# Layer-0 output projection: earlier pre-accumulation, a reordered prefetch plan, and a split last-head sub-norm tail

A Trainium2 kernel in Tile, reviewed for correctness before it was run.

## The reference

~~~python
import math
import jax, jax.numpy as jnp
from jax import lax
import numpy as np
D_MODEL = 1024
BATCH = 1
SEQ = 1024
DEPTH = 2
N_MIXERS = 2
RMS_EPS = 1e-6
ROPE_THETA = 10000.0
Q_BLOCK = 128
MAX_POS_OFFSET = 4096
DA_HEADS = 8
DA_QK_DIM = 64
DA_V_DIM = 2 * DA_QK_DIM
DA_WIDTH = DA_HEADS * DA_V_DIM
MLA_HEADS = 8
MLA_Q_LORA = 384
MLA_KV_LORA = 256
MLA_NOPE = 128
MLA_ROPE = 64
MLA_V = 128
MLA_WIDTH = MLA_HEADS * MLA_V
MLA_IN = MLA_Q_LORA + MLA_KV_LORA + MLA_ROPE + MLA_WIDTH
kernel_name = "hybrid_diffattn_mla_adaln_encoder"
def _rmsnorm(x, g):
    xf = x.astype(jnp.float32)
    y = xf * lax.rsqrt(jnp.mean(xf * xf, axis=-1, keepdims=True) + RMS_EPS)
    return (y * g.astype(jnp.float32)).astype(x.dtype)
def _rope(x, positions):
    d = x.shape[-1]
    half = d // 2
    inv = ROPE_THETA ** (-jnp.arange(half, dtype=jnp.float32) / half)
    ang = positions.astype(jnp.float32)[..., None] * inv
    cos = jnp.cos(ang)[:, :, None, :]
    sin = jnp.sin(ang)[:, :, None, :]
    xf = x.astype(jnp.float32)
    x1, x2 = xf[..., :half], xf[..., half:]
    out = jnp.concatenate([x1 * cos - x2 * sin, x2 * cos + x1 * sin], axis=-1)
    return out.astype(x.dtype)
def _to_blocks(t):
    b, s = t.shape[:2]
    t = t.reshape((b, s // Q_BLOCK, Q_BLOCK) + t.shape[2:])
    return jnp.moveaxis(t, 1, 0)
def _from_blocks(t):
    t = jnp.moveaxis(t, 0, 1)
    return t.reshape((t.shape[0], t.shape[1] * t.shape[2]) + t.shape[3:])
def _lambda_init(layer_idx):
    return 0.8 - 0.6 * math.exp(-0.3 * layer_idx)
def _modulation(c, ada_w, ada_b):
    mod = jax.nn.silu(c) @ ada_w + ada_b
    shift, scale, gate = jnp.split(mod[:, None, :], 3, axis=-1)
    return shift, scale, gate
def _diff_attention(h, positions, w_in, lam_q1, lam_k1, lam_q2, lam_k2, subln_g, w_out, lambda_init):
    b, s, _ = h.shape
    proj = h @ w_in
    q, k, v, z = jnp.split(proj, [DA_WIDTH, 2 * DA_WIDTH, 3 * DA_WIDTH], axis=-1)
    q = _rope(q.reshape(b, s, 2 * DA_HEADS, DA_QK_DIM), positions)
    k = _rope(k.reshape(b, s, 2 * DA_HEADS, DA_QK_DIM), positions)
    q = q.reshape(b, s, DA_HEADS, 2, DA_QK_DIM)
    k = k.reshape(b, s, DA_HEADS, 2, DA_QK_DIM)
    v = v.reshape(b, s, DA_HEADS, DA_V_DIM)
    f32 = jnp.float32
    lam = (jnp.exp(jnp.sum(lam_q1.astype(f32) * lam_k1.astype(f32)))
           - jnp.exp(jnp.sum(lam_q2.astype(f32) * lam_k2.astype(f32))) + lambda_init)
    scale = DA_QK_DIM ** -0.5
    def block(qb):
        sc = jnp.einsum('bqhcd,bkhcd->bhcqk', qb, k, preferred_element_type=f32) * scale
        p = jax.nn.softmax(sc, axis=-1)
        p = p[:, :, 0] - lam * p[:, :, 1]
        return jnp.einsum('bhqk,bkhd->bqhd', p.astype(v.dtype), v)
    o = _from_blocks(lax.map(block, _to_blocks(q)))
    o = _rmsnorm(o, subln_g) * (1.0 - lambda_init)
    o = o.reshape(b, s, DA_WIDTH) * jax.nn.silu(z)
    return o @ w_out
def _mla(h, positions, w_in, q_a_norm_g, w_q_b, kv_a_norm_g, w_kv_b, w_out):
    b, s, _ = h.shape
    proj = h @ w_in
    q_a, c_kv, k_pe, z = jnp.split(
        proj, [MLA_Q_LORA, MLA_Q_LORA + MLA_KV_LORA, MLA_Q_LORA + MLA_KV_LORA + MLA_ROPE], axis=-1)
    q = (_rmsnorm(q_a, q_a_norm_g) @ w_q_b).reshape(b, s, MLA_HEADS, MLA_NOPE + MLA_ROPE)
    q_nope = q[..., :MLA_NOPE]
    q_pe = _rope(q[..., MLA_NOPE:], positions)
    k_pe = _rope(k_pe[:, :, None, :], positions)[:, :, 0]
    kv = (_rmsnorm(c_kv, kv_a_norm_g) @ w_kv_b).reshape(b, s, MLA_HEADS, MLA_NOPE + MLA_V)
    k_nope, v = kv[..., :MLA_NOPE], kv[..., MLA_NOPE:]
    scale = (MLA_NOPE + MLA_ROPE) ** -0.5
    f32 = jnp.float32
    def block(args):
        qn, qp = args
        sc = (jnp.einsum('bqhd,bkhd->bhqk', qn, k_nope, preferred_element_type=f32)
              + jnp.einsum('bqhr,bkr->bhqk', qp, k_pe, preferred_element_type=f32)) * scale
        p = jax.nn.softmax(sc, axis=-1)
        return jnp.einsum('bhqk,bkhd->bqhd', p.astype(v.dtype), v)
    o = _from_blocks(lax.map(block, (_to_blocks(q_nope), _to_blocks(q_pe))))
    o = o.reshape(b, s, MLA_WIDTH) * jax.nn.silu(z)
    return o @ w_out
def setup_inputs(seed: int = 0) -> dict:
    key = jax.random.key(seed)
    ks = jax.random.split(key, 24)
    f32 = jnp.float32
    nrm = lambda k, shape, fan_in: jax.random.normal(k, shape, f32) * (fan_in ** -0.5)
    gain = lambda k, n: 1.0 + 0.02 * jax.random.normal(k, (n,), f32)
    D = D_MODEL
    x = jax.random.normal(ks[0], (BATCH, SEQ, D), f32)
    c = jax.random.normal(ks[1], (BATCH, D), f32)
    offs = jax.random.randint(ks[2], (BATCH, 1), 0, MAX_POS_OFFSET, dtype=jnp.int32)
    positions = offs + jnp.arange(SEQ, dtype=jnp.int32)[None, :]
    return {
        "x": x,
        "c": c,
        "positions": positions,
        "ada_w0": nrm(ks[3], (D, 3 * D), D),
        "ada_b0": 0.02 * jax.random.normal(ks[4], (3 * D,), f32),
        "norm_g0": gain(ks[5], D),
        "w_in0": nrm(ks[6], (D, 4 * DA_WIDTH), D),
        "lam_q1": 0.1 * jax.random.normal(ks[7], (DA_QK_DIM,), f32),
        "lam_k1": 0.1 * jax.random.normal(ks[8], (DA_QK_DIM,), f32),
        "lam_q2": 0.1 * jax.random.normal(ks[9], (DA_QK_DIM,), f32),
        "lam_k2": 0.1 * jax.random.normal(ks[10], (DA_QK_DIM,), f32),
        "subln_g": gain(ks[11], DA_V_DIM),
        "w_out0": nrm(ks[12], (DA_WIDTH, D), DA_WIDTH),
        "ada_w1": nrm(ks[13], (D, 3 * D), D),
        "ada_b1": 0.02 * jax.random.normal(ks[14], (3 * D,), f32),
        "norm_g1": gain(ks[15], D),
        "w_in1": nrm(ks[16], (D, MLA_IN), D),
        "q_a_norm_g": gain(ks[17], MLA_Q_LORA),
        "w_q_b": nrm(ks[18], (MLA_Q_LORA, MLA_HEADS * (MLA_NOPE + MLA_ROPE)), MLA_Q_LORA),
        "kv_a_norm_g": gain(ks[19], MLA_KV_LORA),
        "w_kv_b": nrm(ks[20], (MLA_KV_LORA, MLA_HEADS * (MLA_NOPE + MLA_V)), MLA_KV_LORA),
        "w_out1": nrm(ks[21], (MLA_WIDTH, D), MLA_WIDTH),
        "final_norm_g": gain(ks[22], D),
    }
def reference(x, c, positions,
              ada_w0, ada_b0, norm_g0, w_in0, lam_q1, lam_k1, lam_q2, lam_k2, subln_g, w_out0,
              ada_w1, ada_b1, norm_g1, w_in1, q_a_norm_g, w_q_b, kv_a_norm_g, w_kv_b, w_out1,
              final_norm_g):
    ada_w = (ada_w0, ada_w1)
    ada_b = (ada_b0, ada_b1)
    norm_g = (norm_g0, norm_g1)
    for i in range(DEPTH):
        shift, scale, gate = _modulation(c, ada_w[i], ada_b[i])
        h = _rmsnorm(x, norm_g[i]) * (1.0 + scale) + shift
        if i % N_MIXERS == 0:
            y = _diff_attention(h, positions, w_in0, lam_q1, lam_k1, lam_q2, lam_k2,
                                subln_g, w_out0, _lambda_init(i))
        else:
            y = _mla(h, positions, w_in1, q_a_norm_g, w_q_b, kv_a_norm_g, w_kv_b, w_out1)
        x = x + gate * y
    return _rmsnorm(x, final_norm_g)
_drawn_inputs = setup_inputs
def setup_inputs(seed=0):
    import zlib
    import numpy as np
    out = dict(_drawn_inputs(seed))
    spreads = {}
    factors = {'ada_b0': 2.765,
     'norm_g0': 6.017,
     'lam_q1': 200.0,
     'lam_k1': 64.0,
     'lam_q2': 8.0,
     'lam_k2': 8.0,
     'subln_g': 6.983,
     'ada_b1': 4.924,
     'norm_g1': 8.0,
     'q_a_norm_g': 8.0,
     'kv_a_norm_g': 8.0,
     'final_norm_g': 19.962}
    for name, (base, spread) in spreads.items():
        noise = np.random.default_rng([zlib.crc32(name.encode()), seed]).standard_normal(out[name].shape)
        drawn = base * np.exp(spread * noise) if base else spread * noise
        out[name] = __import__('jax').numpy.asarray(drawn.astype(out[name].dtype))
    for name, factor in factors.items():
        out[name] = (out[name] * factor).astype(out[name].dtype)
    return out
~~~

## The kernel before

This version passed the check below.

Parts that the change does not touch are left out, as marked.

~~~python
import math
from contextlib import ExitStack, nullcontext
import numpy as np
import concourse.bass as bass
import concourse.tile as tile
from concourse import mybir
from concourse._compat import with_exitstack
from concourse.masks import make_identity
F32 = mybir.dt.float32
F32R = mybir.dt.float32r
I32 = mybir.dt.int32
BF16 = mybir.dt.bfloat16
AF = mybir.ActivationFunctionType
ALU = mybir.AluOpType
AX = mybir.AxisListType
PSUM = bass.MemoryType.PSUM
DRAM = bass.MemoryType.DRAM
P = 128
D = 1024
T = 1024
NT = T // P
KT = D // P
HF = 512
NH = 8
QL = 384
KVL = 256
EPS = 1e-6
_W = [("norm_g0", KT), ("ada_bsh0", KT), ("ada_bsc0", KT), ("norm_g1", KT), ("ada_bsh1", KT),
      ("ada_bsc1", KT), ("subln_g", 1), ("q_a_norm_g", 3), ("kv_a_norm_g", 2), ("inv", 1), ("ada_bg0", KT), ("ada_bg1", KT)]
VEC, NVEC = {}, 0
# ... lines 31 to 33 left out
DEF = 7
ROT = 3
# ... lines 36 to 41 left out
Z_PRE = 16
V_LATE = 6
MODS = (2, 2, 2, 2, 3, 2, 0, 0)
QA_V = 16
V_IN = 4
V1_AT = ((2, 4), (3, 4), (0, 6), (0, 6))
OT1_AT = 5
NORM_AT = 4
PRE0 = (0, 0, 0, 0, 0, 0, 1, 1, 1, 2, 1)
PRE1 = (0, 0, 1, 0, 0, 0, 1, 1, 1, 1, 0)
PLAN1 = (1, 0, 3, 6, 2, 5, 9, 4, 8, 7)
OW0 = (3, 4)
OP0 = (6, 4)
OW1 = (2, 4)
OP1 = (12, 4)
LAST = [(((0, 1, 2, 3), 0, HF),), (((0, 1), 0, HF), ((2,), 0, HF), ((3,), 0, 256), ((3,), 256, HF))]
Z_LAST = 4
FILL7 = ((0, 1, 1, 1, 1, 0),) * 4
G_WAIT = 3
G_LATE = 3
G1_AT = 7
VB = (2, 5)
WV1 = 6
ADA_B = 6
WARM_X = (4, 6, 6, 10)
WARM_H = 12
WARM_C = 32
X1_AT = 6
HL_V = (0, 1)
SPLIT_AT = 4
SWAP_AT = 2
PV_AT = 6
FACTOR_AT = (1, 3, 3)
Q_CHUNK = 6
HOLD = 5
SIN_AT = 1
SKEW1 = 3
X_ACT0 = (0, 2)
X_CUT = 256
FIN_LAG = 1
SKEW = 1
GUARD = 2.0 ** 40
FMAX = 3.4028e38
# ... lines 85 to 90 left out
def trunk(ctx: ExitStack, tc: tile.TileContext, A, out):
    nc = tc.nc
    SP, PE, V, S, G = nc.sync, nc.tensor, nc.vector, nc.scalar, nc.gpsimd
    def pool(stack, name, bufs=1, side="left", space=None):
        kw = dict(name=name, bufs=bufs, reuse_waits="tile")
        if space is not None:
            kw["space"] = space
            if space == DRAM:
                kw.pop("reuse_waits")
        else:
            kw["side"] = side
        return stack.enter_context(tc.tile_pool(**kw))
# ... lines 103 to 106 left out
    NB = {}
# ... lines 108 to 116 left out
    def bank(tag, name, shape=None):
        nonlocal turn
        if tag == "acc":
            turn += 1
            if (turn - 1) % (2 + NB.get("accx", 0)) < 2:
                return psa.tile([P, HF], F32, name=name, tag="acc", bufs=2)
            tag = "accx"
        return ps.tile(shape or [P, HF], F32, name=name, tag=tag, bufs=NB[tag])
    dr = pool(ctx, "dr", bufs=1, space=DRAM)
    wst = pool(ctx, "wst", side="right")
    vS = [[dr.tile([4, 2, P, 2, 4, P], F32, name=f"vS{l}_{f}") for f in range(2)] for l in range(2)]
    oS = [dr.tile([NH, 2, 2, P, HF], F32, name=f"oS{l}") for l in range(2)]
    x1S = dr.tile([NT, P, D], F32, name="x1S")
    zS = dr.tile([NH, 2, P, HF], F32, name="zS")
    gateS = [dr.tile([D], F32, name=f"gateS{l}") for l in range(2)]
    ident = const.tile([P, P], F32, name="ident")
    make_identity(nc, ident)
    ones = const.tile([P, P], F32, name="ones")
    V.memset(ones, 1.0)
    cosT = const.tile([P, T], F32, name="cosT")
    sinT = const.tile([P, T], F32, name="sinT")
    vec = const.tile([P, NVEC], F32, name="vec")
# ... lines 139 to 143 left out
    for l in range(2):
        a_ = const.tile([P, KT], F32, name=f"moda{l}")
        b_ = const.tile([P, KT], F32, name=f"modb{l}")
        mods.append((part(f"norm_g{l}"), part(f"ada_bsh{l}"), part(f"ada_bsc{l}"), a_, b_))
    g8 = const.tile([P, 1], F32, name="g8")
    V.tensor_scalar(g8, part("subln_g"), 0.5 * (1.0 - LAM0) * math.sqrt(P) / GUARD, None, op0=ALU.mult)
    qag, kvg, inv = part("q_a_norm_g"), part("kv_a_norm_g"), part("inv")
    neglam = const.tile([P, 1], F32, name="neglam")
    mhalf = const.tile([P, 4], F32, name="mhalf")
    V.memset(mhalf, -0.5)
    def rsqrt(w, n):
        y = sm.tile([P, n], F32, name="rq_y")
        G.tensor_tensor(out=y, in0=w, in1=mhalf[:, :n], op=ALU.pow)
        return y
    def rsqrt8k(w):
        y, u = sm.tile([P, 1], F32, name="rq_y"), sm.tile([P, 1], F32, name="rq_t")
# ... lines 160 to 183 left out
    def fetch_strip(srcs, nks, held=None):
        raws = []
        for src, nk in zip(srcs, nks):
            raw = wst.tile([P, HF], F32, name="wraw", tag="wraw", bufs=2)
            if held is None:
                SP.dma_start(raw[:, : nk * P], src)
            else:
# ... lines 191 to 200 left out
    def split_raw(raw, nk, wp=None, pair_of=None, lo_on=None):
# ... lines 202 to 205 left out
        else:
            h_ = (wp or wst).tile([P, HF], F32R, name="wh", tag="whl", bufs=4 if wp else 6)
            l_ = (wp or wst).tile([P, HF], F32R, name="wl", tag="whl", bufs=4 if wp else 6)
# ... lines 209 to 218 left out
    def strip_half(w, rhs, half):
        hi, lo = w
        acc = bank("acc", "acc")
        n = len(hi)
        for k in range(n):
# ... lines 224 to 226 left out
    def gen_half(w, rhs, half, consume):
        hi, lo = w
        n = len(hi)
        for k in range(n):
            if k == 0:
                acc = bank("acc", "acc")
            rh, rl = rhs[k][half]
            gen_half.last = mm3(acc, hi[k], lo[k], rh, rl, k == 0, k == n - 1)
# ... lines 235 to 237 left out
    def gen_strips(items, w=None):
        w = w or split_strip(items[0][0]())
        raws = items[1][0]()
        for i, (_, rhs, consume) in enumerate(items):
            nxt = ([], [])
            at = [0, 5][: len(raws)]
            for half in range(2):
                for k, _ in enumerate(gen_half(w, rhs, half, lambda acc, half=half, consume=consume: consume(acc, half))):
                    if half == 1 and k in at:
                        for a, b in zip(nxt, split_raw(*raws.pop(0))):
                            a += b
                        if not raws and i + 2 < len(items):
# ... lines 250 to 277 left out
    def rope(rp, acc, half, scale, eng=G):
        cs = slice(half * HF, half * HF + HF)
        raw = rp.tile([P, HF], F32, name="rp_raw", tag="rp", bufs=6)
        sw = rp.tile([P, HF], F32, name="rp_sw", tag="rp", bufs=6)
        r = rp.tile([P, HF], F32, name="rp_r", tag="rp", bufs=6)
# ... lines 283 to 319 left out
    def store_v(l, sp, acc, tt, fh, tag="vst", bufs=None):
        v = sp.tile([P, 2, HF], F32R, name="v_hl", tag=tag, bufs=bufs or VB[l])
# ... lines 322 to 328 left out
    def load_v(vp, l, h, ths=range(2)):
        vt = []
        for th in ths:
            t = vp.tile([P, 2, 4, P], F32R, name="vt", tag="vt", bufs=3)
# ... lines 333 to 348 left out
    def alloc_pt(ap_):
        pth = [ap_.tile([P, 4, 2 * P], F32R, name="pth", tag="pt", bufs=8 if ap_ is not a0b else 6) for _ in range(2)]
        ptl = [ap_.tile([P, 4, 2 * P], F32R, name="ptl", tag="pt", bufs=8 if ap_ is not a0b else 6) for _ in range(2)]
        return pth, ptl
    def softmax_part(ap_, s_ps, zs, bufs=3):
        nm = sm.tile([P, 1], F32, name="nm")
        mk["V"] = V.reduce_max(nm, s_ps, axis=AX.X, negate=True).ins
        e = ap_.tile([P, T], F32, name="e", tag="e", bufs=bufs) if ap_ else s_ps
# ... lines 357 to 361 left out
    def bcast_rows(sp, y, tag, bufs):
        d_ = dr.tile([HF], F32, name="bc_d", tag="bcd", bufs=4)
        SP.dma_start(d_.rearrange("(p t) -> p t", p=P), y)
        b = sp.tile([P, HF], F32, name="bc_s", tag=tag, bufs=bufs)
# ... lines 366 to 369 left out
    def mod_load(src, mp, nb, tag="ada"):
        w = mp.tile([P, D], F32, name="ada", tag=tag, bufs=nb)
        SP.dma_start(w, src)
        return w
    def load_c(pl):
        c1 = pl.tile([P, D], F32, name="c1", tag="xt", bufs=6)
        SP.dma_start(c1[0:1, :], A["c"])
        return c1
    def spread_c(pl, c1):
        th = pl.tile([P, D], F32, name="cth", tag="xt", bufs=6)
# ... lines 380 to 394 left out
    def gen_gate(l, load, c2):
        gcol = sm.tile([P, KT], F32, name="gcol", tag="gcol", bufs=1)
# ... lines 397 to 422 left out
    def h_chunk(l, xn4, k, dst, hp, sub=G, wide=False, act=False, f32=None):
# ... lines 424 to 434 left out
        tmp = f32.rearrange("p (j q) -> p j q", j=4) if f32 is not None else hp.tile([P, n, P], F32, name="h32", tag="h32", bufs=2)
# ... lines 436 to 443 left out
    h0 = [[(Hp.tile([P, HF], F32R, name=f"h0h{k}_{f}"), Hp.tile([P, HF], F32R, name=f"h0l{k}_{f}")) for f in range(2)] for k in range(KT)]
# ... lines 445 to 450 left out
    def load_x(half):
        xs = []
        for j in range(4):
            if half == 1 and j > 1:
                xs.append([wp.tile([P, HF], F32, name="xth", tag="rp", bufs=6) for _ in range(2)])
            else:
                xs.append([p1.tile([P, D], F32, name="xt", tag="xt", bufs=6)])
# ... lines 458 to 461 left out
    def sq_x(xs, on_act=range(4), ss=None):
        if ss is None:
            ss = sm.tile([P, 4], F32, name="xss")[:, : len(xs)]
        for j, x_ in enumerate(xs):
            for i, piece in enumerate(x_):
                dst = ss[:, j : j + 1] if i == 0 else sm.tile([P, 1], F32, name="xs2")
                if j in on_act:
                    junk = p1.tile([P, D], BF16, name="junk", tag="junk", bufs=1)
                    with tc.issue_after(silu[0]):
                        S.activation(junk[:, : piece.shape[1]], piece, AF.Square, accum_out=dst)
                else:
                    junk = p1.tile([P, D], BF16, name="junk2", tag="h32", bufs=2)
# ... lines 474 to 478 left out
    def fetch_wv(src):
        raw = p1b.tile([P, HF], F32, name="wvr", tag="wvr", bufs=2)
# ... lines 481 to 484 left out
    def split_wv(raw, eng=G):
        h_ = p1b.tile([P, HF], F32R, name="wvh", tag="wv", bufs=16)
        l_ = p1b.tile([P, HF], F32R, name="wvl", tag="wv", bufs=16)
# ... lines 488 to 493 left out
    nil = sm.tile([P, 1], F32, name="nil")
# ... lines 495 to 507 left out
    c2 = p1b.tile([P, D], F32, name="c2")
    y0 = [inv_rms(sq_x(xs0[:3], X_ACT0), 3)]
    ss3 = [sm.tile([P, 1], F32, name=f"xs3{i}") for i in range(2)]
    with tc.issue_after(silu[0]):
        S.activation(p1.tile([P, D], BF16, name="junk", tag="junk", bufs=1)[:, :HF], xs0[3][0][:, :HF], AF.Square, accum_out=ss3[0])
    junk3 = p1.tile([P, D], BF16, name="junk2", tag="h32", bufs=2)
# ... lines 514 to 520 left out
    tabS = [dr.tile([4, 32, 256], F32, name=f"tabS{i}") for i in range(3)]
    def angles():
        ang = p1.tile([P, 256], F32, name="ang", tag="rot", bufs=3)
        kk = p1.tile([P, 256], F32, name="kk", tag="rot", bufs=3)
        V.tensor_copy(ang, posi)
        V.tensor_scalar(ang, ang, inv[:, 0:1], None, op0=ALU.mult)
        MAGIC = float(1.5 * 2 ** 23)
# ... lines 528 to 530 left out
        PI = float(np.float32(3.1415925))
# ... lines 532 to 537 left out
    def sines(ang, kk):
        nsin = p1.tile([P, 256], F32, name="nsin", tag="h32", bufs=2)
# ... lines 540 to 556 left out
    def ada_pair():
        t = p1.tile([P, 2, HF], F32R, name="wq0", tag="ada", bufs=ADA_B)
# ... lines 559 to 569 left out
    for k in range(-1, KT + SKEW):
# ... lines 571 to 590 left out
        if k == 2:
            posi = p1.tile([P, 256], I32, name="posi", tag="rot", bufs=3)
# ... lines 593 to 625 left out
    ss1 = sm.tile([P, 4], F32, name="xss")
# ... lines 627 to 633 left out
    for tt in range(4):
        a_, v_ = store_v(0, p1b, vacc[tt], tt, 0)
        if tt == 0:
            with tc.issue_after(a_), tc.issue_after(v_):
# ... lines 638 to 641 left out
                x1_last = norm_x.last
    vacc = [bank("acc", "vacc") for _ in range(4)]
    wv1 = []
    for k in range(KT + SKEW1):
# ... lines 646 to 671 left out
    def v0_tile(tt, fh, wv):
        half, tl = tt // 4, tt % 4
        acc = bank("acc", "vps")
        c_ = slice(tl * P, (tl + 1) * P)
        for k in range(KT):
# ... lines 677 to 682 left out
    KS, QS, GZ = {}, {}, {}
    def k_done(h):
        def f(acc, half):
            rot, fin = rope(wp, acc, half, 1.0, G if h else V)
            def g():
                t = a0a.tile([P, 2, HF], F32R, name="ks", tag="ks", bufs=4)
# ... lines 689 to 692 left out
    def q_done(h):
        def f(acc, half):
            rot, fin = rope(wp, acc, half, SC0, G if h else V)
            def g():
                qa = a0a.tile([P, 2, HF], F32R, name="qa", tag="qs", bufs=4)
                qb = a0a.tile([P, 2, HF], F32R, name="qb", tag="qs", bufs=4)
# ... lines 699 to 702 left out
    def silu_gate(tp, acc):
        th = tp.tile([P, HF], F32, name="zth", tag="rp", bufs=6)
        gz = wst.tile([P, HF], F32, name="gz", tag="gz", bufs=3)
# ... lines 706 to 737 left out
    lam4 = p1b.tile([P, 4, 64], F32, name="lam4", tag="lam", bufs=1)
    SP.dma_start(lam4, A["lam"].to_broadcast([P, 4, 64]))
    lp = sm.tile([P, 2], F32, name="lp")
    for i in range(2):
# ... lines 742 to 752 left out
    def q_tile(h, half, ti, zz, ep, mid=lambda i: None):
        ql = slice(ti * P, (ti + 1) * P)
        zs = [zz[:, ti : ti + 1], sm.tile([P, 1], F32, name="z1")]
        es = []
        qa, qb = QS[h][half]
        for c in range(2):
            s_ps = bank("sc", "s", [P, T])
            for src, fst in ((qa, True), (qb, False)):
                for kc in range(2):
                    PE.matmul(s_ps[:, kc * HF : (kc + 1) * HF], src[:, c, ql], KS[h][kc][:, c, :], start=fst, stop=not fst)
            with tc.issue_after(combined[-1]) if c == 0 and combined else nullcontext():
                es.append(softmax_part(None if c else ep, s_ps, zs[c], 1 if ep is a0a else 3))
            mid(c)
        e0, e1 = es
# ... lines 767 to 772 left out
    for tt in range(8):
        if tt == V_LATE:
            psum("ps2", sc=2, tr=1, pv=1)
            zz0 = sm.tile([P, 4], F32, name="zz")
            first += [zz0, q_tile(0, 0, 0, zz0, a0a)]
# ... lines 778 to 790 left out
    st2b = ExitStack()
    a0b = pool(st2b, "a0b")
    def finish(o, y, l, h, half, dst, ap_, dgs):
        if dst is None:
            b, rb = bcast_rows(ap_, y, "osq", 2 if l else 4)
            def scale():
# ... lines 797 to 808 left out
            return
        rb = bank("m", "rb")
        for j in range(4):
            js = slice(j * P, (j + 1) * P)
            V.tensor_scalar(dgs[:, js], ident, y[:, j : j + 1], None, op0=ALU.mult)
            PE.matmul(rb[:, js], ones, dgs[:, js], start=True, stop=True)
        V.tensor_mul(o, o, rb)
        hi, lo = dst
        S.copy(hi, o)
        V.tensor_sub(lo, o, f32v(hi))
    def head_out(o_, o, sq):
        S.activation(sq, o_, AF.Square, scale=1.0 / GUARD)
        S.mul(o, o_, g8[:, 0:1])
    def subln(o, sq, zz, half, h, dst):
        if dst is None:
            in_turn(G.tensor_mul(o, o, GZ[h][half]))
        else:
            V.tensor_mul(o, o, GZ[h][half])
        def rest():
            pt = bank("acc" if dst is None else "tr", "ssq")
            for j in range(4):
                PE.matmul(pt[:, j : j + 1], sq[:, j * P : (j + 1) * P], ones[:, 0:1], start=True, stop=True)
            w = sm.tile([P, 4], F32, name="sl_w")
            fin = sm.tile([P, 4], F32, name="sl_f")
            V.tensor_mul(fin, zz, zz)
            V.scalar_tensor_tensor(out=w, in0=fin, scalar=P * EPS / GUARD ** 2, in1=pt[:, 0:4], op0=ALU.mult, op1=ALU.add)
            V.scalar_tensor_tensor(out=fin, in0=fin, scalar=FMAX / GUARD ** 2, in1=w, op0=ALU.mult, op1=ALU.is_ge)
            V.tensor_scalar(w, w, 3.0e38, None, op0=ALU.min)
            y = rsqrt(w, 4)
            in_turn(G.tensor_mul(y, y, fin))
            finish(o, y, 0, h, half, dst, a0b if dst is None else None, sq)
        if dst is None and h < NH - 1:
            hooks.append(rest)
        else:
            rest()
    class Tail:
# ... lines 845 to 847 left out
        def turn(self, kh):
            if kh == 0:
                self.pt = alloc_pt(self.c["pt"]) if self.t == 0 else self.mate.pt
                self.mate = None
            transpose_p(self.e, *self.pt, self.t, kh)
        def pv(self, kh):
            c, qp = self.c, self.qp
# ... lines 855 to 859 left out
            if kh == 0 and half not in c["o_"]:
                c["o_"][half] = [bank("pv", "pv"), 2]
                c["open"](half)
            cs = slice((qp % 2) * 256, (qp % 2) * 256 + 256)
            o_ = c["o_"][half]
            pv(o_[0][:, cs], c["vt"], *self.pt, kh)
            if kh == 1:
                o_[1] -= 1
                if not o_[1]:
                    c["close"](half, o_[0], self.zz)
    class Mate(Tail):
        def __init__(self, qp, c):
            self.qp, self.t, self.c, self.zz = qp, 1, c, c["zz"]
            self.store = dr.tile([2, P, D], F32, name="pS", tag="pS", bufs=3)
            self.onG = int(c["h"] == NH - 2)
        def move(self, t, e):
            eT = self.c["pool"].tile([P, D], F32, name="eT", tag="eT", bufs=self.c["nT"])
            mk["V"] = V.transpose(eT.rearrange("p (c k j) -> p c k j", c=4, j=32), e.rearrange("p (k c i) -> p c k i", c=4, i=32)).ins
            mk["SP"] = SP.dma_start(self.store[t], eT).ins
        def fetch(self):
            self.raw = self.c["pool"].tile([P, 2, 4, 256], F32, name="pr", tag="pr", bufs=1)
# ... lines 881 to 883 left out
        def views(self, kh):
            return self.raw.rearrange("p t a (k j) -> p k (t a) j", j=32)[:, kh * 4 : kh * 4 + 4], [
                x_[kh].rearrange("p k (a j) -> p k a j", j=32) for x_ in self.pt]
        def high(self):
            if closing[0]:
# ... lines 889 to 891 left out
        def spread(self):
            self.pt = alloc_pt(self.c["pt"])
            for kh in range(2):
                r, (hi, lo) = self.views(kh)
# ... lines 896 to 911 left out
    def begin():
        for f in prep.pop(now[0], ()):
            f()
    def settle(e, tail, mate, t, qp, ctx_, late):
        n = now[0]
        def load(th):
            ctx_.setdefault("vt", []).extend(load_v(ctx_["vp"], ctx_["l"], ctx_["h"], (th,)))
        if not t and qp == 0:
            prep.setdefault(n + 1, []).append(lambda: load(0))
            prep.setdefault(n + (2 if late else 4), []).insert(0, lambda: load(1))
        if mate:
            mate.move(t, e)
            if t:
                prep.setdefault(n + 2, []).append(mate.fetch)
                post.setdefault(n + SPLIT_AT, []).append(mate.high)
                post.setdefault(n + SPLIT_AT + 1, []).append(mate.low)
                due.setdefault(n + PV_AT + (qp == 0 and ctx_["h"] == NH - 2), []).extend([lambda: mate.pv(0), lambda: mate.pv(1)])
        elif t and not (late and qp == 3):
            due.setdefault(n + (3 if late and qp == 0 else 2), []).extend([lambda: tail.pv(0), lambda: tail.pv(1)])
    def after_scores(fill, i, between=False):
        todo_ = due.pop(now[0], [])
        new = hooks[:]
        if between and todo_:
            todo_.pop(0)()
        if tails[1]:
            tails[1].turn(0)
        fill(i)
        for j in range(max(2, len(todo_))):
            if todo_:
                todo_.pop(0)()
            if j < 2:
                fill(i + 1 + j)
# ... lines 944 to 959 left out
    def attn0(h, fills, extra=None, late=None):
        def close(half, o_, zz):
# ... lines 962 to 964 left out
            o = a0b.tile([P, HF], F32, name="o", tag="o", bufs=2)
            sq = a0b.tile([P, HF], F32, name="osq", tag="osq", bufs=4)
            head_out(o_, o, sq)
            subln(o, sq, zz, half, h, None)
        ctx_ = dict(pool=a0b, vp=a0b, pt=a0b, l=0, h=h, open=lambda half: None, close=close, o_={})
        for qp in range(4):
            half = qp // 2
            if qp % 2 == 0:
                zz = ctx_["zz"] = first.pop(0) if first else sm.tile([P, 4], F32, name="zz")
            for t in range(2):
# ... lines 975 to 986 left out
                if early:
                    e0 = first.pop()
                else:
                    e0 = q_tile(h, half, (qp * 2 + t) % 4, zz, a0b, mid)
                    fill(2)
                tail = Tail(qp, t, e0, zz, ctx_)
                if t and not (late and qp == 3):
                    due.setdefault(now[0] + 2, []).extend([lambda tail=tail: tail.pv(0), lambda tail=tail: tail.pv(1)])
                if not early:
                    after_scores(fill, 3)
# ... lines 997 to 1001 left out
        if late:
            run_tails(lambda i: extra(8 + i))
            while hooks:
                hooks.pop(0)()
            return ctx_["late"]
    for h in range(NH - 1):
        attn0(h, lambda i: FILL0[i])
    def load_ot(dst, src):
        for part_, src_ in zip(dst, src):
            SP.dma_start(f32v(part_), src_)
    class OutW:
        def __init__(self, l, pre, npre, nraw):
            self.l, self.pre, self.npre, self.nraw, self.late, self.nlate = l, pre, npre, nraw, None, 0
            self.gb = pre.tile([P, D], F32, name="gb", tag="gb", bufs=1)
            SP.dma_start(self.gb, gateS[l][None, :].to_broadcast([P, D]))
        def fetch(self, f, h):
            raw = self.pre.tile([P, HF], F32, name="wor", tag="wor", bufs=self.nraw)
            SP.dma_start(raw, A[f"w_out{self.l}"][f, h])
# ... lines 1020 to 1022 left out
        def split(self, raw, h, spare=False):
# ... lines 1024 to 1028 left out
            hi = wpool.tile([P, HF], F32R, name="woh", tag=tag, bufs=nb)
            lo = wpool.tile([P, HF], F32R, name="wol", tag=tag, bufs=nb)
# ... lines 1031 to 1038 left out
    class Pre:
        def __init__(self, OT, W0):
            self.OT, self.W0, self.accs, self.n = OT, W0, [], 0
        def step(self):
            if not self.accs:
                self.accs = [bank("acc", "oacc") for _ in range(2)]
            for i in range(2):
                mm_o(self.accs[i], self.OT, self.W0, self.n, 0, i)
            self.n += 1
    def out_proj(OT, ow, W0, pre, wpool, xpool, nlate, nx, xsrc, tile_done, group_done):
        nonlocal turn
        ow.late, ow.nlate = wpool, nlate
        for gi in range(2):
            fulls = []
            for i in range(4):
                full = xpool.tile([P, D], F32, name="xfull", tag="xfull", bufs=nx)
                SP.dma_start(full, xsrc[gi * 4 + i])
                fulls.append(full)
            for f in range(2):
# ... lines 1058 to 1060 left out
                if first:
                    turn = len(accs)
                accs += [bank("acc", "oacc") for _ in range(4 - len(accs))]
                W = []
                for h in range(NH):
                    W.append(W0[h] if first and h < len(W0) else ow.load(f, h))
                last = gi == 1 and f == 1
                def resid(i, a=0, b=HF, acc=None):
                    y = wpool.tile([P, HF], F32, name="oy", tag="oy", bufs=2)
                    cs = slice(f * HF + a, f * HF + b)
                    V.tensor_mul(y[:, a:b], (acc or accs[i])[:, a:b], ow.gb[:, cs])
                    add = V.tensor_add(fulls[i][:, cs], fulls[i][:, cs], y[:, a:b])
                    tile_done(gi * 4 + i, fulls[i], cs.start, cs.stop, add)
                if last:
                    for tiles, a, b in LAST[ow.l]:
                        part = None
                        if a:
                            part = bank("acc", "oaccb")
                        for h in range(NH):
                            for i in tiles:
# ... lines 1081 to 1095 left out
    def xt2k(name):
        return xp.tile([P, HF], F32R, name=name, tag="x", bufs=16)
    def pair(pl, name):
        return pl.tile([P, HF], F32R, name=name + "h"), pl.tile([P, HF], F32R, name=name + "l")
    def extra0(i):
        nonlocal xp, ow
        if i < Z_LAST:
            return
        if i == Z_LAST:
# ... lines 1105 to 1108 left out
            xp = pool(stX, "xp", side="right")
            OT.extend([(xt2k("oth0"), xt2k("otl0")), None] for _ in range(NH))
            op = pool(stO, "OT0", side="right")
            for h in EARLY:
                OT[h][1] = pair(op, f"ot{h}_")
            o7.append(op.tile([P, HF], F32, name="o7"))
            o7.append(op.tile([P, HF], F32, name="sq7"))
            pw = pool(stO, "pw0", side="right")
            ow = OutW(0, pw, *OW0)
            ot = [lambda h=h: load_ot(OT[h][0], [oS[0][h, 0, i] for i in range(2)]) for h in range(NH - 1)]
            todo.extend(pre_plan(ot, ow, OW0[0], W0))
        for _ in range(-(-len(todo) // max(1, 7 - i))):
            todo.pop(0)()
        for _ in range(PRE0[i]):
            pre0.step()
    def pre_plan(ot, ow, npre, W0):
        plan, raws = [], []
        for h in range(len(ot) + 2):
            if h < len(ot):
                plan.append(ot[h])
            if h < npre + 3:
                plan.append(lambda h=h: raws.append(ow.fetch(0, h)))
            if 2 <= h < npre + 5:
                plan.append(lambda h=h - 2: W0.append(ow.split(raws[h], h, h >= npre)))
        return plan
    EARLY = (0, 1, 2, NH - 1)
    OT, W0, o7, todo, ow = [], [], [], [], None
    pre0 = Pre(OT, W0)
    def late0(o_, zz):
        o, sq = o7
        head_out(o_, o, sq)
        return lambda: subln(o, sq, zz, 1, NH - 1, OT[NH - 1][1])
    tail0 = attn0(NH - 1, lambda i: FILL7[i] if i < Z_LAST else (0,) * 6, extra0, late0)
    assert not prep and not post and not due
    mk.clear()
# ... lines 1144 to 1147 left out
    KP = [kpp.tile([P, HF], F32R, name=f"kps{f}") for f in range(2)]
    psum("ps3", accx=3, tr=2, m=1)
    sth = ExitStack()
    h1p = pool(sth, "h1")
# ... lines 1152 to 1156 left out
    for h in range(3, NH - 1):
        OT[h][1] = pair(p3, f"ot{h}_")
    ss1 = [sm.tile([P, 4], F32, name="ss1") for _ in range(2)]
    def done0(tt, full, a, b, add):
# ... lines 1161 to 1163 left out
        junk = p3.tile([P, D], BF16, name="tjunk", tag="tjunk", bufs=1)
# ... lines 1165 to 1168 left out
    def group0(gi, fulls):
# ... lines 1170 to 1178 left out
        if gi == 0:
            side.add(lambda: w4.append(strip1(0)), None, lambda: w4.append(strip1(6, h1p)))
    ot = [lambda h=h: load_ot(OT[h][1], [oS[0][h, 1, i] for i in range(2)]) for h in range(NH - 1)]
    side.add(None, None, *ot[:3], tail0, *ot[3:])
    out_proj(OT, ow, W0, pre0, p3, p3x, *OP0, [A["x"][tt] for tt in range(NT)], done0, group0)
    st3.close()
    stO.close()
    stC = ExitStack()
    up = pool(stC, "u", side="right")
    def ut(name, spare=False, dt=F32R):
        return up.tile([P, HF], dt, name=name, tag="us" if spare else "u", bufs=4 if spare else 12)
    def uv(name, dt=F32R):
        return ub.tile([P, HF], dt, name=name, tag="u", bufs=8)
    TC = {}
# ... lines 1193 to 1200 left out
    def rpt(name, dt=F32):
        return wp.tile([P, HF], dt, name=name, tag="rp", bufs=6)
# ... lines 1203 to 1212 left out
    def h1q(q, half):
        return [h1[4 * q + k][half] for k in range(4)]
    def split_t(n, k, t, dst):
        TC.setdefault(n, {})[k] = dst
        S.copy(dst[0], t)
        V.tensor_sub(dst[1], t, f32v(dst[0]))
    def tmp4(name):
        return p4.tile([P, HF], F32, name=name, tag="zraw", bufs=6)
    def combos():
# ... lines 1222 to 1225 left out
        for k in range(4):
# ... lines 1227 to 1241 left out
            split_t(4, k, t4, [pl.tile([P, HF], F32R, name="t4" + x_, tag=tag, bufs=4) for x_ in "hl"])
# ... lines 1243 to 1259 left out
    def ahead(raws):
        hi, lo = [], []
        def part():
            for a, b in zip((hi, lo), split_raw(*raws.pop(0))):
                a += b
        return (hi, lo), {0: part, 5: part}
    def lora(n, dst, gvec, width, raw, part, lag):
        craw = [[None, None] for _ in range(n)]
        sums = [None, None]
        def put(i, half, acc):
# ... lines 1270 to 1272 left out
            if i == 0:
                sums[half] = pv1.tile([P, HF], F32, name="csum", tag="csum", bufs=2)
# ... lines 1275 to 1284 left out
        def norm(half):
            pt = bank("tr", "cps", [P, 4, P])
            for j in range(4):
                PE.matmul(pt[:, 0, j : j + 1], sums[half][:, j * P : (j + 1) * P], ones[:, 0:1], start=True, stop=True)
            wv = sm.tile([P, 4], F32, name="c_w")
            V.tensor_scalar(wv, pt[:, 0, 0:4], 1.0 / width, EPS, op0=ALU.mult, op1=ALU.add)
            y = rsqrt(wv, 4)
            rb = wp.tile([P, HF], F32, name="rb", tag="rp", bufs=6)
            def spread():
                tr = bank("tr", "rbp", [P, 4, P])
                for j in range(4):
                    PE.transpose(tr[:, j, :], y[:, j : j + 1].to_broadcast([P, P]), ident)
                S.copy(t3(rb), tr)
                scale()
            def scale(i=0):
# ... lines 1300 to 1308 left out
            def split(i):
                t = craw[i][half]
                dst[i][half] = hi, lo = part(), part()
                S.copy(hi, t)
                V.tensor_sub(lo, t, f32v(hi))
            norms.append(spread)
        return put
    CK, CQ = [[None, None] for _ in range(2)], [[None, None] for _ in range(3)]
    ckput = lora(2, CK, kvg, KVL, lambda: pv1.tile([P, HF], F32, name="craw", tag="wv1", bufs=4), lambda: ckp.tile([P, HF], F32R, name="ck", tag="ck", bufs=8), 1)
# ... lines 1318 to 1339 left out
    def z_fetch(p):
        for m, f in ((0, 0), (0, 1), (1, 0), (1, 1)):
            raw = p4.tile([P, HF], F32, name="zraw", tag="zraw", bufs=6)
            SP.dma_start(raw, A["w_s1"][6 + 2 * p + m, f])
            zraw.append(raw)
    def z_weights():
        for _ in range(1, NH // 2):
# ... lines 1347 to 1349 left out
            s1 = p4.tile([P, HF], F32, name="zs1", tag="zraw", bufs=6)
# ... lines 1351 to 1360 left out
    def gate_out(h, half, c_, dst):
        th = wst.tile([P, HF], F32, name="zth", tag="gz", bufs=3)
        S.activation(th, c_, AF.Tanh, scale=0.5)
        V.scalar_tensor_tensor(out=dst, in0=th, scalar=1.0, in1=c_, op0=ALU.add, op1=ALU.mult)
        SP.dma_start(zS[h, half], dst)
    qraw = []
    zw = z_weights()
# ... lines 1368 to 1375 left out
    def product(rhs):
        hi, lo = zq.pop(0)
        zq.append(next(zw, None))
        acc = bank("acc", "zacc")
# ... lines 1380 to 1409 left out
    def load_wk(fh):
        for k in range(2):
            raw = wst.tile([P, HF], F32, name="wvr", tag="wraw", bufs=2)
            SP.dma_start(raw, A["w_v1"][k, fh])
            h_, l_ = [pv1.tile([P, HF], F32R, name="wv" + x_, tag="wv1", bufs=4) if fh else ut("wv" + x_, True) for x_ in "hl"]
# ... lines 1415 to 1441 left out
    gcol1 = sm.tile([P, KT], F32, name="gcol", tag="gcol", bufs=1)
# ... lines 1443 to 1489 left out
    def qp_done(h):
        def f(acc, half):
            rot, fin = rope(wp, acc, half, SC1)
            def g():
                qa = ap.tile([P, 2, HF], F32R, name="qpa", tag="qps", bufs=4)
                qb = ap.tile([P, 2, HF], F32R, name="qpb", tag="qps", bufs=4)
# ... lines 1496 to 1518 left out
    def scores1(h, half, ti, zz, mid=None):
        c = h % 2
        ql = slice(ti * P, (ti + 1) * P)
        s_ps = bank("sc", "s1", [P, T])
        qh, qlo = QN[h][half]
        qa, qb = QP[h - c][half]
# ... lines 1525 to 1531 left out
        for i, (lhs, rhs) in enumerate(ops):
            for kc in range(2):
                pin(PE.matmul(s_ps[:, kc * HF : (kc + 1) * HF], lhs, rhs(kc), start=i == 0, stop=i == 4))
            if i == SPL1:
                if tails[0]:
                    tails[0].turn(1)
                while swing:
                    swing.pop(0)()
            if mid:
                mid(i)
        return softmax_part(ap, s_ps, zz[:, ti : ti + 1], 2)
    first1 = []
    def attn1(h, fills, extra=None, late=None):
        def open_(half):
            if late or half not in ctx_["gz"]:
                ctx_["gz"][half] = wst.tile([P, HF], F32, name="gz1", tag="gz", bufs=3)
                SP.dma_start(ctx_["gz"][half], zS[h, half])
        def factor(half, zz):
            n = now[0]
            gz = ctx_["gz"][half] = wst.tile([P, HF], F32, name="gz1", tag="gz", bufs=3)
            SP.dma_start(gz, zS[h, half])
            d_ = dr.tile([HF], F32, name="bc_d", tag="bcd", bufs=4)
            b = ap2.tile([P, HF], F32, name="bc_s", tag="osq", bufs=2)
# ... lines 1555 to 1557 left out
            def in_():
                with behind("SP"):
                    SP.dma_start(b, d_[None, :].to_broadcast([P, HF]))
            def mul():
                in_turn(G.tensor_mul(t3(gz), t3(gz), b.rearrange("p (q t) -> p t q", t=4)))
# ... lines 1563 to 1565 left out
        def close(half, o_, zz):
# ... lines 1567 to 1569 left out
            o = ap2.tile([P, HF], F32, name="o1", tag="o", bufs=2)
            V.scalar_tensor_tensor(out=o, in0=o_, scalar=0.5, in1=ctx_["gz"][half], op0=ALU.mult, op1=ALU.mult)
            if late:
                V.reciprocal(zz, zz)
                finish(o, zz, 1, h, half, None, ap2, None)
                return
            b = ctx_["b"].pop(half)
            def split():
                with behind("S"):
# ... lines 1579 to 1585 left out
            hooks.append(split)
        ctx_ = dict(pool=ap2, vp=ap, pt=apt, l=1, h=h, open=open_, close=close, nT=2, o_={}, gz={}, b={})
        for qp in range(4):
            half = qp // 2
            if qp % 2 == 0:
                zz = ctx_["zz"] = first1.pop(0) if first1 else sm.tile([P, 4], F32, name="zz1")
            mate = Mate(qp, ctx_) if qp % 2 == 0 and not late else None
            for t in range(2):
# ... lines 1594 to 1599 left out
                early = bool(first1)
                e = first1.pop() if early else scores1(h, half, ti, zz)
                split_ = post.pop(now[0], [])
                while split_ and not late:
                    split_.pop(0)()
                tail = None if mate else Tail(qp, t, e, zz, ctx_)
                settle(e, tail, mate, t, qp, ctx_, late)
# ... lines 1607 to 1617 left out
        if late:
            run_tails(lambda i: extra(8 + i))
            while hooks:
                hooks.pop(0)()
            return ctx_["late"]
    stream1.step(QA_V)
# ... lines 1624 to 1644 left out
    side.flush()
    psum("ps5", sc=2, tr=1, pv=1)
    zz0 = sm.tile([P, 4], F32, name="zz1")
    def v1_next(i):
        if i in V1_MID:
            v1_tile(v1_left[0], 1, *v1_buf[V1_BUF[v1_left.pop(0)]])
    v1_next(-2)
    v1_next(-1)
# ... lines 1653 to 1659 left out
    for h in range(NH - 1):
        attn1(h, lambda i: FILL1[i], lambda i: next(gate1, None))
        while late_qp:
            late_qp.pop(0)()
        stream1.step(sum(steps1[: h + 2]) - stream1.count)
    assert next(gate1, 0) == 0
# ... lines 1666 to 1670 left out
    o7 = [op.tile([P, HF], F32, name="o17"), op.tile([P, HF], F32, name="dg17")]
    pw = pool(stO, "pw1", side="right")
    ow = OutW(1, pw, *OW1)
    W0 = []
    pre1 = Pre(OT1, W0)
    ot = [lambda h=h: load_ot(OT1[h][0], [oS[1][h, 0, i] for i in range(2)]) for h in range(NH - 1)]
    todo = pre_plan(ot, ow, OW1[0], W0)
    todo = [todo[i] for i in PLAN1] + todo[len(PLAN1):]
    def extra1(i):
        for _ in range(-(-len(todo) // max(1, 7 - i))):
            todo.pop(0)()
        for _ in range(PRE1[i]):
            pre1.step()
    def late1(o_, zz, gz):
        o, dgs = o7
        V.scalar_tensor_tensor(out=o, in0=o_, scalar=0.5, in1=gz, op0=ALU.mult, op1=ALU.mult)
        def f():
            V.reciprocal(zz, zz)
            finish(o, zz, 1, NH - 1, 1, OT1[NH - 1][1], None, dgs)
        return f
    closing[0] = True
# ... lines 1692 to 1703 left out
    fg = p6.tile([P, D], F32, name="fg")
    SP.dma_start(fg, A["final_norm_g"].to_broadcast([P, D]))
    G.tensor_scalar(fg, fg, -1.0 / 8192, None, op0=ALU.mult)
    held = []
    w_ = [p6.tile([P, 1], F32, name=f"tw{tt}") for tt in range(NT)]
    def done1(tt, full, a, b, add):
        ss = sm.tile([P, 1], F32, name="tss")
        junk = p6.tile([P, HF], BF16, name="tjunk", tag="tjunk", bufs=1)
        S.activation(junk[:, : b - a], full[:, a:b], AF.Square, accum_out=ss)
        if tt == NT - 1 and b == D:
            with tc.issue_after(add.ins):
                held.pop()()
        w = w_[tt]
        if a == 0:
# ... lines 1718 to 1721 left out
        if b == D:
# ... lines 1723 to 1731 left out
            SP.dma_start(out[tt][:, :HF], full[:, :HF])
    out_proj(OT1, ow, W0, pre1, p6, p6, *OP1, [x1S[tt] for tt in range(NT)], done1, lambda gi, fulls: None)
    st6.close()
    stO.close()
    stX.close()
    pst.close()
_ROPE_INV = (10000.0 ** (-np.arange(32) / 32)).astype(np.float32)
def layout(inputs):
    I = {k: np.asarray(v) for k, v in inputs.items()}
    ca = np.ascontiguousarray
    A = {}
# ... lines 1743 to 1776 left out
    small["inv"] = ca(np.tile(_ROPE_INV, 4).reshape(P, 1))
# ... lines 1778 to 1789 left out
def kernel(**inputs):
# ... lines 1791 to 1793 left out
    A = layout(inputs)
    arrays, aps = {}, {}
    for name, a in A.items():
        arrays[f"in_{name}"] = a
        aps[name] = nc.dram_tensor(f"in_{name}", a.shape, mybir.dt.from_np(a.dtype), kind="ExternalInput").ap()
    out = nc.dram_tensor("out_y", (NT, P, D), F32, kind="ExternalOutput").ap()
# ... lines 1800 to 1804 left out
~~~

## The change

The change starts the layer-0 output projection's pre-accumulation two row tiles earlier, during the last differential-attention head. A hand-written order, `PLAN0`, pulls weight fetches and splits forward and sends the broadcast gate load last. The accumulators now hold both `acc` banks sooner, so the last head's sum-of-squares product moves to the `tr` bank. The last half-head's closing step is split in two, so that other side work separates the row factor from the PE broadcast that uses it.

~~~diff
--- before.py
+++ after.py
@@ -46,9 +46,10 @@
 V_IN = 4
 V1_AT = ((2, 4), (3, 4), (0, 6), (0, 6))
 OT1_AT = 5
 NORM_AT = 4
-PRE0 = (0, 0, 0, 0, 0, 0, 1, 1, 1, 2, 1)
+PRE0 = (0, 0, 0, 0, 1, 1, 1, 0, 1, 1, 1)
+PLAN0 = (1, 3, 0, 5, 6, 2, 9, 8, 11, 4, 12, 7, 14, 15, 10, 17, 13, 18, 16, 19)
 PRE1 = (0, 0, 1, 0, 0, 0, 1, 1, 1, 1, 0)
 PLAN1 = (1, 0, 3, 6, 2, 5, 9, 4, 8, 7)
 OW0 = (3, 4)
 OP0 = (6, 4)
@@ -818,15 +819,16 @@
         V.tensor_sub(lo, o, f32v(hi))
     def head_out(o_, o, sq):
         S.activation(sq, o_, AF.Square, scale=1.0 / GUARD)
         S.mul(o, o_, g8[:, 0:1])
+    ends = []
     def subln(o, sq, zz, half, h, dst):
         if dst is None:
             in_turn(G.tensor_mul(o, o, GZ[h][half]))
         else:
             V.tensor_mul(o, o, GZ[h][half])
         def rest():
-            pt = bank("acc" if dst is None else "tr", "ssq")
+            pt = bank("acc" if h < NH - 1 else "tr", "ssq")
             for j in range(4):
                 PE.matmul(pt[:, j : j + 1], sq[:, j * P : (j + 1) * P], ones[:, 0:1], start=True, stop=True)
             w = sm.tile([P, 4], F32, name="sl_w")
             fin = sm.tile([P, 4], F32, name="sl_f")
@@ -835,9 +837,12 @@
             V.scalar_tensor_tensor(out=fin, in0=fin, scalar=FMAX / GUARD ** 2, in1=w, op0=ALU.mult, op1=ALU.is_ge)
             V.tensor_scalar(w, w, 3.0e38, None, op0=ALU.min)
             y = rsqrt(w, 4)
             in_turn(G.tensor_mul(y, y, fin))
-            finish(o, y, 0, h, half, dst, a0b if dst is None else None, sq)
+            if dst is None:
+                finish(o, y, 0, h, half, None, a0b, sq)
+            else:
+                ends.append(lambda: finish(o, y, 0, h, half, dst, None, sq))
         if dst is None and h < NH - 1:
             hooks.append(rest)
         else:
             rest()
@@ -1012,9 +1017,10 @@
     class OutW:
         def __init__(self, l, pre, npre, nraw):
             self.l, self.pre, self.npre, self.nraw, self.late, self.nlate = l, pre, npre, nraw, None, 0
             self.gb = pre.tile([P, D], F32, name="gb", tag="gb", bufs=1)
-            SP.dma_start(self.gb, gateS[l][None, :].to_broadcast([P, D]))
+        def gate(self):
+            SP.dma_start(self.gb, gateS[self.l][None, :].to_broadcast([P, D]))
         def fetch(self, f, h):
             raw = self.pre.tile([P, HF], F32, name="wor", tag="wor", bufs=self.nraw)
             SP.dma_start(raw, A[f"w_out{self.l}"][f, h])
             return raw
@@ -1115,9 +1121,10 @@
             o7.append(op.tile([P, HF], F32, name="sq7"))
             pw = pool(stO, "pw0", side="right")
             ow = OutW(0, pw, *OW0)
             ot = [lambda h=h: load_ot(OT[h][0], [oS[0][h, 0, i] for i in range(2)]) for h in range(NH - 1)]
-            todo.extend(pre_plan(ot, ow, OW0[0], W0))
+            plan = pre_plan(ot, ow, OW0[0], W0) + [ow.gate]
+            todo.extend(plan[j] for j in PLAN0)
         for _ in range(-(-len(todo) // max(1, 7 - i))):
             todo.pop(0)()
         for _ in range(PRE0[i]):
             pre0.step()
@@ -1178,9 +1185,9 @@
         side.add(*[lambda k=k: chunk(k) for k in ((0, 4, 1, 5, 2, 6, 3, 7) if gi else range(KT))])
         if gi == 0:
             side.add(lambda: w4.append(strip1(0)), None, lambda: w4.append(strip1(6, h1p)))
     ot = [lambda h=h: load_ot(OT[h][1], [oS[0][h, 1, i] for i in range(2)]) for h in range(NH - 1)]
-    side.add(None, None, *ot[:3], tail0, *ot[3:])
+    side.add(None, None, ot[0], tail0, *ot[1:3], lambda: ends.pop()(), *ot[3:])
     out_proj(OT, ow, W0, pre0, p3, p3x, *OP0, [A["x"][tt] for tt in range(NT)], done0, group0)
     st3.close()
     stO.close()
     stC = ExitStack()
@@ -1670,8 +1677,9 @@
     OT1 = [[pair(op, f"o1a{h}"), pair(op, f"o1b{h}") if h == NH - 1 else None] for h in range(NH)]
     o7 = [op.tile([P, HF], F32, name="o17"), op.tile([P, HF], F32, name="dg17")]
     pw = pool(stO, "pw1", side="right")
     ow = OutW(1, pw, *OW1)
+    ow.gate()
     W0 = []
     pre1 = Pre(OT1, W0)
     ot = [lambda h=h: load_ot(OT1[h][0], [oS[1][h, 0, i] for i in range(2)]) for h in range(NH - 1)]
     todo = pre_plan(ot, ow, OW1[0], W0)
~~~

## The check

The check is the build for the chip, then a run in the instruction-level simulator with its race detector on. The run must end, and the outputs must be finite and agree with the reference within bounds. The ways it can end:

A. it passes
B. a data race: two accesses to the same memory (SBUF, PSUM or DRAM) that nothing orders, a PSUM bank conflict among them
C. a semaphore race: a wait that different increments can meet, or an increment or clear that is not ordered with a wait and can change what the wait sees
D. deadlock or hang: instructions wait on each other for ever, whether the build finds the cycle, the simulator stops, or the run times out
E. NaN or inf turns up in an output or on the way
F. wrong values: finite, but they differ from the reference by more than the check allows
G. a read of memory that was never written or still holds another tile's data, or an access out of bounds
H. the build refuses the kernel: no space, an operand or instruction that the hardware rules do not allow, or a check of the builder such as low-precision accumulation
I. the chip stops the program with an error

## The review, before the run

**`acc` banks (highest risk).** `Pre.step` takes both `acc` slots at its first call and holds them until `out_proj`. The first nonzero `PRE0` entry moves from i=6 to i=4, so any other `acc` request after that point that feeds the accumulation itself would never get a slot.
- Z strip of head 7: `FILL7` gives 4 steps × 4 tiles = 16, which is enough for its 2 halves × 8 k. From `Z_LAST` on, fills are `(0,) * 6`.
- Head 6, half 1: its last `pv` is due two tiles after n=55, at head 7 i=1. Its `rest` goes through `hooks` and should run about i=2, before i=4. The code that drains `hooks` is not shown.
- Head 7, half 0: tile i=3 closes at i=5, after the accumulators are taken. The old condition would have asked for `acc` there. `bank("acc" if h < NH - 1 else "tr", "ssq")` removes that request.

**`tr` with one slot in `ps2`.** At i=5 the four ssq matmuls wait for `sq` from ScalarE, and the next transpose waits for VectorE's read of `pt`. That read needs `zz`, which is complete after i=3. Nothing in this chain needs a later PE instruction, so there is no cycle. The four one-column `start=True` products clear flags but not data (the Trainium skill, PSUM page), and only columns 0:4 are read. The default `[P, HF]` shape is one bank, the same size as `[P, 4, P]`.

**`PLAN0`.** `pre_plan` with seven loads and npre=3 yields 2+2+3+3+3+3+2+1 = 19 entries. With `ow.gate` that makes 20.
- `PLAN0` has 20 distinct indices, 0..18 plus 19.
- Fetches are 1,3,5,8,11,14 and splits are 6,9,12,15,17,18. Both are in ascending head order, so `raws[h]` and `W0` keep their meaning.
- Each split follows its fetch. At most four raws are live against `nraw` = 4: fetch 4 follows split 0, and fetch 5 follows splits 1 and 2.

**Step counts.** `todo` pops 7, 7, 6 at i=4, 5, 6.
- After i=4: splits 0,1 and loads 0,1 are done; step 0 is safe.
- After i=5: splits 0–3 and loads 0–3 are done; step 1 is safe.
- After i=6: everything is done; steps 2–5 are safe.
- The new `PRE0` sums to 6, as before, which equals `len(W0)`. Its length stays 11.
- No `oS` load moves to an earlier tile than in the old plan, so the DRAM reads stay behind their stores.

**Gate.** `gb` is first written at i=6 and read only in `resid`. The layer-1 object calls `ow.gate()` at once, so no path leaves `gb` unwritten.

**Split tail.** `tail0` runs `rest`, which appends to `ends`. The later side entry pops exactly that one closure.
- The closure keeps `o`, `sq`, `y` and `dst`. `o7` lives in `op` until `stO.close()`, after `out_proj`.
- `y` holds an `rq_y` slot for two more side entries. No shown code calls `rsqrt` between them.
- `sq` is overwritten as `dgs` only after the ssq matmuls read it; the tile dependency orders this.
- The side list grows from 10 to 11 entries. `ends` is entry 7 and the last load entry 11. They are needed only in group 1, by heads 7 and 6. Group 0 covers 16 head passes, so there is room if the side queue steps about once per head; those lines are not shown.

**Spare weight slots.** Splits 3–5 probably take the six `whl` slots. Split 3 moves to i=5, still after the Z strip's last matmul.

**Numerics.** The heads accumulate in the same order, and the sub-norm formula is unchanged.

**Least trust:** the ssq product in the single `tr` slot while both `acc` slots are held. A leftover `acc` user or a delayed `tr` evacuation there could deadlock the build.

A 86%, B 2%, C 1%, D 5%, E 1%, F 2%, G 2%, H 1%, I 0%

Forecast: A.

## The result

The version passed the check. It also gave the right result on a Trainium2 chip.

## An earlier try

An earlier version of this change deadlocked:

~~~text
DeadlockException: Deadlock detected!
Tile wraw_7836 (needed by I-7837, InstDMACopy from kernel.py::190) is waiting for a slot of tag 'wraw' (without tag= or offset=, a tile's tag is its name) of pool 'wst' (bufs=2); all of that tag's slots are held by wraw_7800, wraw_7802.
Tile ssq_6858 (needed by I-6859, InstMatmult from kernel.py::832) is waiting for a slot of tag 'acc' of pool 'psacc' (bufs=2); all of that tag's slots are held by oacc_6782, oacc_6783.
Tile wor_7152 (needed by I-7153, InstDMACopy from kernel.py::1025) is waiting for a slot of tag 'wor' (without tag= or offset=, a tile's tag is its name) of pool 'pw0' (bufs=4); all of that tag's slots are held by wor_6770, wor_6880, wor_6882, wor_6892.
If the tiles on a line above must be live at the same time, raise bufs= for their tag or give some of them another tag.
  line 1808, in kernel: with tile.TileContext(nc) as tc:
~~~

From that version to this one:

~~~diff
--- before.py
+++ after.py
@@ -821,19 +821,19 @@
         S.activation(sq, o_, AF.Square, scale=1.0 / GUARD)
         S.mul(o, o_, g8[:, 0:1])
     ends = []
     def subln(o, sq, zz, half, h, dst):
         if dst is None:
             in_turn(G.tensor_mul(o, o, GZ[h][half]))
         else:
             V.tensor_mul(o, o, GZ[h][half])
         def rest():
-            pt = bank("acc" if dst is None else "tr", "ssq")
+            pt = bank("acc" if h < NH - 1 else "tr", "ssq")
             for j in range(4):
                 PE.matmul(pt[:, j : j + 1], sq[:, j * P : (j + 1) * P], ones[:, 0:1], start=True, stop=True)
             w = sm.tile([P, 4], F32, name="sl_w")
             fin = sm.tile([P, 4], F32, name="sl_f")
             V.tensor_mul(fin, zz, zz)
             V.scalar_tensor_tensor(out=w, in0=fin, scalar=P * EPS / GUARD ** 2, in1=pt[:, 0:4], op0=ALU.mult, op1=ALU.add)
             V.scalar_tensor_tensor(out=fin, in0=fin, scalar=FMAX / GUARD ** 2, in1=w, op0=ALU.mult, op1=ALU.is_ge)
             V.tensor_scalar(w, w, 3.0e38, None, op0=ALU.min)
             y = rsqrt(w, 4)
~~~

## Why

The riskiest point is who holds the two `acc` slots while head 7 is still running.

`Pre.step` asks for both with `self.accs = [bank("acc", "oacc") for _ in range(2)]`. The same tiles are carried into `out_proj`, where they must sum all eight heads before `resid` reads them. They are therefore held from the first step until well after the last attention tile.

The first nonzero entry of the old `PRE0` is index 6; in the new one it is index 4. Head 7's first half is complete when tile 3's product runs. That product is queued by `due.setdefault(now[0] + 2, [])`, so it falls at tile 5. `close` then reaches `subln`, which calls `rest()` at once because of `if dst is None and h < NH - 1`. In the old order this sum-of-squares tile came before the accumulators and found `acc` free. In the new order it comes after them.

The earlier try decides this. It differs from the passing version only in the `bank` line. For heads 0 to 6 both conditions give `acc`, and for head 7's second half both give `tr`. The only request that changes is head 7's first half, so `ssq_6858` is that tile.

In code order the holders `oacc_6782` and `oacc_6783` come first and the waiter `ssq_6858` second. The waiter needs a slot that is freed only after `resid`. `resid` needs head 7's first-half output, which is scaled by the `y` computed from this `ssq`. The cycle closes there; the lines that carry that output into `OT` are left out.

The `wor` line fits as a consequence. Fetches 0 to 2 precede the first step and fetches 3 to 5 follow it, so `wor_6880`, `wor_6882` and `wor_6892` are fetches 3 to 5. `wor_6770` is one of the first three, very probably fetch 2, whose split comes only at tile 5. Their splits had not finished, so the next fetch found no slot. Which engine order held the splits back, and the exact cause of the `wraw` wait, are not settled.

The repair sends the request to `tr`. `psum("ps2", sc=2, tr=1, pv=1)` gives one such slot. Four banks for `sc`, one each for `tr` and `pv`, and two for `acc` make eight, so a third `acc` slot would not have fitted. The transposes, whose code is left out, presumably share the single `tr` slot. Its reader, the `scalar_tensor_tensor` that writes `w`, takes as data `fin`, made from `zz`, and the four ssq products, so it waits for no value that is computed later.

`PLAN0` is a permutation of 0 to 19, with fetches at 1, 3, 5, 8, 11, 14 and splits at 6, 9, 12, 15, 17, 18, both in head order. `W0` grows in head order, so `mm_o(self.accs[i], self.OT, self.W0, self.n, 0, i)` pairs the right head with the right weights. The pops are 7, 7 and 6, so loads and splits 0 and 1 precede step 0 and those up to 3 precede step 1. Swapping two fetches but not their splits would give another head's weights; not run.

Index 19 is `ow.gate`. Leaving it out, or leaving out `ow.gate()` for layer 1, would leave `gb` unwritten when `resid` reads it; not run.

`ends` receives one closure, from `tail0`, and the side list calls `ends.pop()()` three entries later. Putting that entry first would pop an empty list, provided the side queue keeps its order; not run.

The runs do not show whether the change is faster.

## On a chip

The chip run gave the right result, so for this version correctness there does not rest on the simulator alone; nothing shown measures speed. In general the Trainium skill's PSUM page says the chip raises no error when one group's start flag clears another group's written-bits, so the four ssq products sharing a `tr` bank rest on the code: each is a single complete product, and nothing accumulates onto it afterwards.

## The review in hindsight

The forecast was right, and one step decided it: "Head 7, half 0: tile i=3 closes at i=5, after the accumulators are taken. The old condition would have asked for `acc` there." The earlier try is exactly that old condition, and it deadlocked on an `ssq` tile waiting behind two `oacc` tiles. The review also chose this spot as deserving the least trust.

The review then followed the request into its new slot and closed the `tr` chain, where it could have stopped at seeing `acc` gone.

In code order one bound is loose. It allows "At most four raws" against `nraw` = 4, but counting `PLAN0` in code order gives three: fetches 0 to 2, then two splits, then fetches 3 and 4, then a split before fetch 5. It does no harm to the conclusion: in the schedule a slot stays held until its split is done, and the earlier try's report shows all four held at once.

## What to carry to other kernels

When accumulators are opened earlier, list every later request for the same tag until the accumulators are read out, including requests made in callbacks such as a head's closing step. If the accumulators hold all of the tag's slots and one of those requests feeds the accumulation itself, the slots can never be freed and the build finds a deadlock. After moving that request to another tag, check that neither its reader nor the readers of the new tag's other tiles depend on anything behind the held slots. In a deadlock report with several waiting tiles, start from the one whose holders depend on it; the others may only be consequences.
